# A change to a kernel

A Trainium2 kernel in Tile. Each change is traced through the code before it is run; then its result is given, and at the end why.

## The inputs

From the reference program:

~~~python
D_MODEL = 1024
BATCH = 1
SEQ = 1024
DEPTH = 2
CTX_LEN = 256
GRID_W = 64
HEAD_DIM = 64
D_MIX = D_MODEL
D_LRU = D_MIX // 2
LRU_BLOCKS = D_LRU // HEAD_DIM
LRU_BLOCK = D_LRU // LRU_BLOCKS
LRU_CONV_W = 4
LRU_PAD = (2, 1)
LRU_C = 8.0
GA_HEADS = D_MIX // 4 // HEAD_DIM
GA_KV = GA_HEADS // 2
WA_HEADS = D_MIX // 4 // HEAD_DIM
WA_KV = WA_HEADS // 2
WINDOW = 128
Q_BLOCK = 128
D_FF = 2816
FFN_CONV_W = 3
FFN_PAD = (1, 1)
ROPE_BASE = 10000.0
EPS = 1e-6
NEG_INF = -1e30
ATTN_SCALE = HEAD_DIM ** -0.5
IN_SPLITS = (D_LRU, D_LRU, GA_HEADS * HEAD_DIM, GA_KV * HEAD_DIM, GA_KV * HEAD_DIM,
             WA_HEADS * HEAD_DIM, WA_KV * HEAD_DIM, WA_KV * HEAD_DIM)
D_IN = sum(IN_SPLITS)
kernel_name = "hymba_style_rglru_gqa_swa_convffn_dit"
_drawn_inputs = setup_inputs
def setup_inputs(seed: int = 0) -> dict:
    key = jax.random.key(seed)
    ks = jax.random.split(key, 26)
    f32 = jnp.float32
    def nrm(k, shape, s):
        return jax.random.normal(k, shape, f32) * s
    u = jax.random.uniform(ks[12], (DEPTH, 2, D_LRU), f32, 0.9, 0.999)
    a0 = u ** (1.0 / LRU_C)
    lam = jnp.log(a0) - jnp.log1p(-a0)
    return {
        "x": nrm(ks[0], (BATCH, SEQ, D_MODEL), 1.0),
        "c": nrm(ks[1], (BATCH, D_MODEL), 1.0),
        "ctx": nrm(ks[2], (BATCH, CTX_LEN, D_MODEL), 1.0),
        "c_ctx": nrm(ks[3], (D_MODEL,), 1.0),
        "w_mod": nrm(ks[4], (DEPTH, D_MODEL, 6 * D_MODEL), 0.5 * D_MODEL ** -0.5),
        "b_mod": nrm(ks[5], (DEPTH, 6 * D_MODEL), 0.02),
        "norm1_g": 1.0 + nrm(ks[6], (DEPTH, D_MODEL), 0.05),
        "w_in": nrm(ks[7], (DEPTH, D_MODEL, D_IN), D_MODEL ** -0.5),
        "lru_conv_w": nrm(ks[8], (DEPTH, LRU_CONV_W, D_LRU), LRU_CONV_W ** -0.5),
        "lru_conv_b": nrm(ks[9], (DEPTH, D_LRU), 0.01),
        "lru_w_a": nrm(ks[10], (DEPTH, 2, LRU_BLOCKS, LRU_BLOCK, LRU_BLOCK), LRU_BLOCK ** -0.5),
        "lru_b_a": nrm(ks[11], (DEPTH, 2, D_LRU), 0.01),
        "lru_w_x": nrm(ks[13], (DEPTH, 2, LRU_BLOCKS, LRU_BLOCK, LRU_BLOCK), LRU_BLOCK ** -0.5),
        "lru_b_x": nrm(ks[14], (DEPTH, 2, D_LRU), 0.01),
        "lru_lam": lam,
        "ga_q_norm_g": 1.0 + nrm(ks[15], (DEPTH, HEAD_DIM), 0.05),
        "ga_k_norm_g": 1.0 + nrm(ks[16], (DEPTH, HEAD_DIM), 0.05),
        "wa_sink": nrm(ks[17], (DEPTH, WA_HEADS), 0.5),
        "w_out": nrm(ks[18], (DEPTH, D_MIX, D_MODEL), D_MIX ** -0.5),
        "norm2_g": 1.0 + nrm(ks[19], (DEPTH, D_MODEL), 0.05),
        "w_up": nrm(ks[20], (DEPTH, D_MODEL, 2 * D_FF), D_MODEL ** -0.5),
        "ffn_conv_w": nrm(ks[21], (DEPTH, FFN_CONV_W, 2 * D_FF), FFN_CONV_W ** -0.5),
        "ffn_conv_b": nrm(ks[22], (DEPTH, 2 * D_FF), 0.01),
        "w_down": nrm(ks[23], (DEPTH, D_FF, D_MODEL), D_FF ** -0.5),
        "final_norm_g": 1.0 + nrm(ks[24], (D_MODEL,), 0.05),
    }
def setup_inputs(seed=0):
    import zlib
    import numpy as np
    out = dict(_drawn_inputs(seed))
    spreads = {}
    factors = {'lru_b_a': 45.345,
     'lru_b_x': 24.375,
     'ga_q_norm_g': 8.0,
     'ga_k_norm_g': 8.0,
     'wa_sink': 64.0,
     'norm2_g': 3.007,
     'ffn_conv_b': 8.0}
    for name, (base, spread) in spreads.items():
        noise = np.random.default_rng([zlib.crc32(name.encode()), seed]).standard_normal(out[name].shape)
        drawn = base * np.exp(spread * noise) if base else spread * noise
        out[name] = jnp.asarray(drawn.astype(out[name].dtype))
    for name, factor in factors.items():
        out[name] = (out[name] * factor).astype(out[name].dtype)
    return out
~~~

## The kernel

This version passes the check below. Parts that the changes do not touch are left out, as marked.

~~~python
import math
from contextlib import ExitStack
import numpy as np
import concourse.bass as bass
import concourse.tile as tile
from concourse import mybir
F32 = mybir.dt.float32
F32R = mybir.dt.float32r
BF16 = mybir.dt.bfloat16
AF = mybir.ActivationFunctionType
OP = mybir.AluOpType
AX = mybir.AxisListType
P = 128
D = 1024
KT = D // P
SEQ = 1024
CTX = 256
TOK = SEQ + CTX
DEPTH = 2
HD = 64
DFF = 2816
NH = DFF // P
EPS = 1e-6
CHUNKS = {"c": (0, CTX), "A": (CTX, 512), "B": (CTX + 512, 512), "B0": (CTX + 512, 256), "B1": (CTX + 768, 256)}
PAD = 1288
PC, PL = 2, 260
NROW = 116
O_N1, O_N2, O_CW, O_CB, O_BA, O_BX, O_LAM, O_BM, O_FG = 0, 8, 16, 32, 36, 44, 52, 60, 108
SB0 = 16640
SB_END = 229368
class Region:
    def __init__(self, b, base, size):
        self.b, self.base, self.size, self.at = b, base, size, 0
    def take(self, name, shape, dtype=F32):
        t = self.b.sb(name, shape, dtype, self.base + self.at)
        n = int(np.prod(shape[1:])) * (2 if dtype == BF16 else 4)
        self.at += (n + 31) // 32 * 32
        assert self.at <= self.size, (name, self.at, self.size)
        return t
class Builder:
    def __init__(self, tc, io):
        self.tc, self.nc, self.io = tc, tc.nc, io
        self.n = 0
        self.ps_i = {}
    def sb(self, name, shape, dtype, off):
        self.n += 1
        return self.nc.alloc_sbuf_tensor_at(f"{name}_{self.n}", list(shape), dtype, offset=off).ap()
    def bank(self, ring):
        i = self.ps_i.get(ring, 0)
        self.ps_i[ring] = i + 1
        return self.banks[ring[i % len(ring)]]
    def act(self, out, in_, func=AF.Copy, **kw):
        return self.nc.scalar.activation(out, in_, func, **kw)
    def mm(self, out, lhsT, rhs, start, stop):
        return self.nc.tensor.matmul(out, lhsT, rhs, start=start, stop=stop)
    def tr(self, out, in_, n=P):
        return self.nc.tensor.transpose(out, in_, self.ident[:n, :n])
    def stt(self, out, in0, scalar, in1, op0, op1, eng=None):
        return (eng or self.nc.vector).scalar_tensor_tensor(out, in0, scalar, in1, op0=op0, op1=op1)
    def split(self, hi, lo, src, pool_lo=False):
        self.act(hi, src)
        if pool_lo:
            self.nc.gpsimd.tensor_tensor(lo, src, hi.bitcast(F32), op=OP.subtract)
        else:
            self.nc.vector.tensor_sub(lo, src, hi.bitcast(F32))
    def gemm(self, out, terms):
        n = len(terms) * 3
        i = 0
        for (wh, wl), (xh, xl) in terms:
            for a, b in ((wh, xh), (wh, xl), (wl, xh)):
                self.mm(out, a, b, i == 0, i == n - 1)
                i += 1
    def layout(self):
        at = SB0
        def reg(size):
            nonlocal at
            r = Region(self, at, size)
            at += size
            return r
        self.rc = reg(15840)
        self.A0 = at; at += 40 * 2048
        self.H0 = at; at += 8 * 5120
# ... lines 83 to 89 left out
    def wslot(self, off=None):
        if off is None:
            off = self.W0 + (self.w_i % 6) * 4096
            self.w_i += 1
        return self.sb("w", [P, 1024], F32R, off)
    def rawslot(self):
        t = self.sb("raw", [P, 1024], F32, self.R0 + (self.r_i % 2) * 4096)
        self.r_i += 1
        return t
    def weight(self, src, kk, n, offs=(None, None), pool_lo=True):
        raw = self.rawslot()
        self.nc.sync.dma_start(raw.rearrange("p (k n) -> p k n", k=kk), src)
        hi, lo = self.wslot(offs[0]), self.wslot(offs[1])
        self.split(hi, lo, raw, pool_lo=pool_lo)
        return hi.rearrange("p (k n) -> p k n", k=kk), lo.rearrange("p (k n) -> p k n", k=kk)
    def xtile(self, k, ch):
        if ch == "c":
            t = self.sb("ac", [P, 2, CTX], F32R, self.A0 + (32 + k) * 2048)
            return t[:, 0], t[:, 1]
        i = (0 if ch == "A" else 16) + 2 * k
        return tuple(self.sb("a", [P, 512], F32R, self.A0 + (i + j) * 2048) for j in range(2))
    def xlo(self, k, ch):
        if ch == "c":
            return self.A0 + (32 + k) * 2048 + 1024
        return self.A0 + ((0 if ch == "A" else 16) + 2 * k + 1) * 2048
    def new_x(self, chunks):
        return {ch: [self.xtile(k, ch) for k in range(KT)] for ch in chunks}
    def constants(self):
        nc, io, rc = self.nc, self.io, self.rc
        cst = self.sb("cst", [P, 516 + 128], F32, self.X0)
        nc.sync.dma_start(cst, io["cst"])
        self.ident = rc.take("ident", [P, P])
        nc.vector.tensor_copy(self.ident, cst[:, 0:128])
        self.identb = rc.take("identb", [P, P], BF16)
        nc.vector.tensor_copy(self.identb, cst[:, 0:128])
        self.masks = rc.take("masks", [P, 4, P], BF16)
        nc.vector.tensor_copy(self.masks.rearrange("p a b -> p (a b)"), cst[:, 128:640])
        self.bm = rc.take("bm", [P, 4])
        nc.vector.tensor_copy(self.bm, cst[:, 640:644])
        self.ones = rc.take("ones", [P, 1])
        nc.vector.memset(self.ones, 1.0)
        self.epsc = rc.take("epsc", [P, 1])
        nc.vector.memset(self.epsc, EPS)
        self.rope_at = rc.base + rc.at
        rc.take("rope", [P, 8, 2, HD])
        self.pcol = [rc.take("pcol", [P, NROW]) for _ in range(DEPTH)]
        self.fcol = [rc.take("fcol", [P, 4, 44]) for _ in range(DEPTH)]
        self.mod = [rc.take("mod", [P, 6, 2, KT]) for _ in range(DEPTH)]
        self.gs = [rc.take("gs", [P, 2, 2, KT]) for _ in range(DEPTH)]
        self.cond = rc.take("cond", [P, KT, 32])
        self.lcol = rc.take("lcol", [P, DEPTH, 4, 8])
        self.qkg = [rc.take("qkg", [P, 2, HD]) for _ in range(DEPTH)]
        self.sink = [rc.take("sink", [P, 4]) for _ in range(DEPTH)]
        self.small = [rc.take("small", [P, 60]) for _ in range(4)]
        self.mt = [rc.take("mt", [P, 32]) for _ in range(3)]
    def load_x(self, ch):
        nc, io = self.nc, self.io
        c0, n = CHUNKS[ch]
        src = io["ctx"][0] if ch == "c" else io["x"][0, c0 - CTX:c0 - CTX + n]
        o = self.A0 + {"A": 24, "B": 16, "c": 32}[ch] * 2048
        toks = []
        for b in range(n // P):
            t = self.sb("xt", [P, D], F32, o + b * 4096)
            nc.sync.dma_start(t, src[b * P:(b + 1) * P, :])
            toks.append(t)
        for k in range(KT):
            ps = self.bank((0, 1, 2, 3) if ch == "A" else (4, 5))
            for b, t in enumerate(toks):
                self.tr(ps[:, b * P:(b + 1) * P], t[:, k * P:(k + 1) * P])
            dst = self.h[k][:, c0:c0 + n]
            if k % 2:
                nc.vector.tensor_copy(dst, ps[:, :n])
            else:
                self.act(dst, ps[:, :n])
    def htiles(self):
        return [self.sb("h", [P, TOK], F32, self.H0 + k * 5120) for k in range(KT)]
    def load_rope(self):
        self.rope = self.sb("rope", [P, 8, 2, HD], F32, self.rope_at)
        self.nc.sync.dma_start(self.rope.rearrange("p t a d -> p t (a d)"),
                               self.io["rope"].rearrange("(t p) d -> p t d", p=P))
    def params_early(self):
        nc, io = self.nc, self.io
        craw = self.sb("craw", [16, P], F32, self.X0 + 4096)
        nc.sync.dma_start(craw[0:8], io["c"][0].rearrange("(k p) -> k p", p=P))
        nc.sync.dma_start(craw[8:16], io["c_ctx"].rearrange("(k p) -> k p", p=P))
        ps = self.bank((6,))
        self.tr(ps[:, :16], craw, 16)
        nc.vector.memset(self.cond, 0.0)
        self.act(self.cond[:, :, 0:2], ps[:, :16].rearrange("p (c k) -> p k c", c=2), AF.Silu)
    def params_load(self, l, o):
        nc, io = self.nc, self.io
        ra = self.sb("ra", [NROW, P], F32, o)
        rows = [(io["norm1_g"][l], O_N1, 8), (io["norm2_g"][l], O_N2, 8),
                (io["lru_conv_w"][l].rearrange("a b -> (a b)"), O_CW, 16),
                (io["lru_conv_b"][l], O_CB, 4),
                (io["lru_b_a"][l].rearrange("a b -> (a b)"), O_BA, 8),
                (io["lru_b_x"][l].rearrange("a b -> (a b)"), O_BX, 8),
                (io["lru_lam"][l].rearrange("a b -> (a b)"), O_LAM, 8),
                (io["b_mod"][l], O_BM, 48), (io["final_norm_g"], O_FG, 8)]
        for src, r, n in rows:
            nc.sync.dma_start(ra[r:r + n], src.rearrange("(k p) -> k p", p=P))
            yield
        rb = self.sb("rb", [88, 2, P], F32, o + 512)
        fw = io["ffn_conv_w"][l]
        nc.sync.dma_start(rb[:, 0], fw[0:2].rearrange("a (k p) -> (a k) p", p=P))
        nc.sync.dma_start(rb[0:44, 1], fw[2].rearrange("(k p) -> k p", p=P))
        nc.sync.dma_start(rb[44:88, 1], io["ffn_conv_b"][l].rearrange("(k p) -> k p", p=P))
        yield
        nc.sync.dma_start(self.qkg[l][:, 0], io["ga_q_norm_g"][l].partition_broadcast(P))
        nc.sync.dma_start(self.qkg[l][:, 1], io["ga_k_norm_g"][l].partition_broadcast(P))
        nc.sync.dma_start(self.sink[l], io["wa_sink"][l].partition_broadcast(P))
        yield
        ps = self.bank((4,))
        self.tr(ps[:, :NROW], ra, NROW)
        self.act(self.pcol[l], ps[:, :NROW])
        ps = self.bank((5,))
        for j in range(2):
            self.tr(ps[:, j * 88:(j + 1) * 88], rb[:, j], 88)
        self.act(self.fcol[l].rearrange("p a b -> p (a b)"), ps[:, :176])
        yield
    def lru_cols(self, l):
        nc = self.nc
        pc, lc = self.pcol[l], self.lcol[:, l]
        nc.vector.tensor_scalar(lc[:, 0:2].rearrange("p a b -> p (a b)"), pc[:, O_BA:O_BA + 16], 0.5, None,
                                op0=OP.mult)
        lam = pc[:, O_LAM:O_LAM + 8]
        s = self.small[3]
        e, z, z2, t, r = (s[:, 8 * i:8 * i + 8] for i in range(5))
# ... lines 218 to 220 left out
        self.act(e, e, AF.Exp)
        nc.vector.tensor_scalar(z, e, 2.0, None, op0=OP.add)
        nc.vector.reciprocal(z, z)
        nc.vector.tensor_tensor(z, z, e, op=OP.mult)
        nc.vector.tensor_tensor(z2, z, z, op=OP.mult)
        nc.vector.memset(t, 1.0 / 19.0)
        for n in range(17, 0, -2):
            nc.vector.tensor_tensor(t, t, z2, op=OP.mult)
            nc.vector.tensor_scalar(t, t, 1.0 / n, None, op0=OP.add)
        nc.vector.tensor_tensor(t, t, z, op=OP.mult)
        self.stt(t, t, 2.0, r, OP.mult, OP.add)
        nc.vector.tensor_scalar(lc[:, 2], t, 2.0, None, op0=OP.mult)
        nc.vector.tensor_scalar(lc[:, 3], t, -4.0, None, op0=OP.mult)
    def mod_step(self, l, step, raw=None):
        nc = self.nc
        j, k = divmod(step, KT)
        if raw is None:
            raw = self.rawslot()
        nc.sync.dma_start(raw, self.io["w_mod"][l][k * P:(k + 1) * P, j * D:(j + 1) * D])
        if k == 0:
            self.mod_ps = self.bank((7,))
        for g in range(4):
            self.nc.tensor.matmul(self.mod_ps[32 * g:32 * g + 32, :256], self.cond[:, k],
                                  raw[:, g * 256:(g + 1) * 256], start=(k == 0), stop=(k == KT - 1),
                                  tile_position=(0, 32 * g))
        if k < KT - 1:
            return
        s = self.sb("ms", [P, 256], F32, self.MS0)
        nc.vector.tensor_copy(s, self.mod_ps[:, :256])
        ps = self.bank((6,))
        for f in range(2):
            self.tr(ps[:, f * P:(f + 1) * P], s[:, f * P:(f + 1) * P])
        v = ps[:, :256].rearrange("p (f g c) -> p c g f", f=2, g=4)
        bm = self.pcol[l][:, O_BM + 8 * j:O_BM + 8 * j + 8].rearrange("p (g f) -> p g f", f=2)
        for c in range(2):
            nc.vector.tensor_tensor(self.mod[l][:, j, c].rearrange("p (g f) -> p g f", f=2), v[:, c], bm,
                                    op=OP.add)
        if j in (1, 4):
            w = 0 if j == 1 else 1
            g = self.pcol[l][:, (O_N1, O_N2)[w]:(O_N1, O_N2)[w] + 8]
            for c in range(2):
                self.stt(self.gs[l][:, w, c], self.mod[l][:, j, c], 1.0, g, OP.add, OP.mult)
    def mod_fill(self):
        for s in range(16, 48):
            self.mod_step(0, s, self.sb("mraw", [P, 1024], F32, self.X0 + 35872) if s < 32 else None)
            yield
    def rstd_from(self, out, v, t):
        nc = self.nc
        self.act(out, v, AF.Sqrt)
        nc.vector.reciprocal(out, out)
        nc.vector.tensor_tensor(t, out, out, op=OP.mult)
        nc.vector.tensor_tensor(t, t, v, op=OP.mult)
        nc.vector.tensor_scalar(t, t, -0.5, 1.5, op0=OP.mult, op1=OP.add)
        nc.vector.tensor_tensor(out, out, t, op=OP.mult)
    def stats_add(self, ch, k):
        nc = self.nc
        c0, n = CHUNKS[ch]
        src = self.h[k][:, c0:c0 + n]
        if k < 2:
            acc = self.sb("acc", [P, n], F32, self.T0 + 2048 * k)
            self.act(acc, src, AF.Square)
            self.acc = [acc] if k == 0 else self.acc + [acc]
        else:
            sq = self.sb("sq", [P, n], F32, self.T0 + 2048 * (2 + k % 3))
            self.act(sq, src, AF.Square)
            if k == 3:
                nc.gpsimd.tensor_tensor(self.acc[1], self.acc[1], sq, op=OP.add)
            else:
                nc.vector.tensor_add(self.acc[0], self.acc[0], sq)
            if k == 6:
                nc.vector.tensor_add(self.acc[0], self.acc[0], self.acc[1])
    def stats_fin(self, ch):
        nc = self.nc
        n = CHUNKS[ch][1]
        nb = n // P
        ps = self.bank((6,))
        for b in range(nb):
            self.mm(ps[:, b:b + 1], self.acc[0][:, b * P:(b + 1) * P], self.ones, True, True)
        s = self.small[{"A": 0, "B": 1, "c": 2, "B0": 1, "B1": 2}[ch]]
        v, y, t = s[:, 0:nb], s[:, 8:8 + nb], s[:, 16:16 + nb]
        nc.vector.tensor_scalar(v, ps[:, :nb], 1.0 / D, EPS, op0=OP.mult, op1=OP.add)
        self.rstd_from(y, v, t)
        return y
    def norm_apply(self, l, w, ch, x, y):
        nc = self.nc
        c0, n = CHUNKS[ch]
        c = 1 if ch == "c" else 0
        bc = self.bank((4, 5))
        for b in range(n // P):
            self.tr(bc[:, b * P:(b + 1) * P], y[:, b:b + 1].to_broadcast([P, P]))
        for k in range(KT):
            t = self.sb("nt", [P, n], F32, self.xlo(k, ch))
            sh = self.mod[l][:, 3 * w, c, k:k + 1]
            self.stt(t, self.h[k][:, c0:c0 + n], self.gs[l][:, w, c, k:k + 1], bc[:, :n], OP.mult, OP.mult)
            hi, lo = x[k]
            if k in (2, 5):
                self.act(t, t, AF.Identity, bias=sh)
                self.act(hi, t)
                nc.gpsimd.tensor_tensor(lo, t, hi.bitcast(F32), op=OP.subtract)
                continue
            self.act(hi, t, AF.Identity, bias=sh)
            self.stt(lo, t, sh, hi.bitcast(F32), OP.add, OP.subtract)
    def stats(self, ch):
        for k in range(KT):
            self.stats_add(ch, k)
        return self.stats_fin(ch)
    def norm(self, l, w, ch, x):
        self.norm_apply(l, w, ch, x, self.stats(ch))
    def load_bd(self, l):
        nc = self.nc
        bd = self.sb("bd", [P, 2, 2, 4, P], F32, self.H0 + 6 * 5120)
        nc.gpsimd.memset(bd, 0.0)
        for a, name in ((0, "lru_w_a"), (1, "lru_w_x")):
            for o in range(2):
                for d in range(2):
                    src = self.io[name][l, d].rearrange("(t o) c e -> o c t e", o=2)[o]
                    nc.sync.dma_start(bd[64 * o:64 * o + 64, a, d, :, 64 * o:64 * o + 64], src)
        self.bd = bd
    def proj(self, l, i, ch, x, w, ring):
        n = CHUNKS[ch][1]
        ps = self.bank(ring)
        self.gemm(ps[:, :n], [((w[0][:, k], w[1][:, k]), x[ch][k]) for k in range(KT)])
        return i, ch, ps[:, :n]
    def lru_evac(self, l, i, ch, ps):
        ct, gate = divmod(i, 2)
        c0, n = CHUNKS[ch]
        if not gate:
            r = self.lru_raw(ct)
            p0 = PC if ch == "c" else PL + c0 - CTX
            self.act(r[:, p0:p0 + n], ps)
        else:
            self.act(self.lru_gate(ct)[:, c0:c0 + n], ps, AF.Gelu_apprx_tanh)
    def lslot(self, i, w=TOK):
        return self.sb("lru", [P, w], F32, self.X0 + i * 5120 + (32 if i else 0))
    def lru_raw(self, ct):
        if ct not in self.raws:
            r = self.raws[ct] = self.lslot(0, PAD)
            for a, b in ((0, 2), (258, 260), (1284, 1286)):
                self.nc.gpsimd.memset(r[:, a:b], 0.0)
        return self.raws[ct]
    def lru_gate(self, ct):
        if ct not in self.gates:
            self.gates[ct] = self.lslot(2)
        return self.gates[ct]
    def lru_conv(self, l, ct):
        pc = self.pcol[l]
        r = self.raws[ct]
        u = self.lslot(1)
        cw = lambda i: pc[:, O_CW + 4 * i + ct:O_CW + 4 * i + ct + 1]
        for p0, c0, n in ((PC, 0, CTX), (PL, CTX, SEQ)):
            self.act(u[:, c0:c0 + n], r[:, p0:p0 + n], AF.Identity, bias=pc[:, O_CB + ct:O_CB + ct + 1],
                     scale=cw(2))
            for i, s in ((0, -2), (1, -1), (3, 1)):
                self.stt(u[:, c0:c0 + n], r[:, p0 + s:p0 + s + n], cw(i), u[:, c0:c0 + n], OP.mult, OP.add)
        return u
    def lru(self, l, ct, u):
# ... lines 377 to 379 left out
        for d in range(2):
            j = 4 * d + ct
            A, B, C = (self.lslot(3 + (self.lru_i + q) % 4) for q in range(3))
            self.lru_i += 3
            for dst, a in ((A, 0), (B, 1)):
                for ch in ("c", "A", "B"):
                    c0, n = CHUNKS[ch]
                    ps = self.bank((4, 5))
                    self.mm(ps[:, :n], self.bd[:, a, d, ct], u[:, c0:c0 + n], True, True)
                    self.act(dst[:, c0:c0 + n], ps[:, :n], AF.Tanh, scale=0.5, bias=lc[:, a, j:j + 1])
            self.act(C, A, AF.Tanh, scale=lc[:, 2, j:j + 1], bias=lc[:, 2, j:j + 1])
            self.act(A, A, AF.Exp, scale=lc[:, 3, j:j + 1], bias=lc[:, 3, j:j + 1])
            self.stt(C, A, 1.0, C, OP.add, OP.mult)
            nc.vector.tensor_scalar(A, C, -1.0, 1.0, op0=OP.mult, op1=OP.add)
            self.stt(C, A, 1.0, C, OP.add, OP.mult)
            self.act(C, C, AF.Sqrt, scale=0.25)
            self.stt(B, B, 1.0, u, OP.add, OP.mult)
            nc.vector.tensor_tensor(B, B, C, op=OP.mult)
            scan = nc.vector.tensor_tensor_scan
            if d == 0:
                scan(C, A, B, 0.0, OP.mult, OP.add)
            else:
                scan(C[:, :CTX][:, ::-1], A[:, :CTX][:, ::-1], B[:, :CTX][:, ::-1], 0.0, OP.mult, OP.add)
                scan(C[:, CTX:][:, ::-1], A[:, CTX:][:, ::-1], B[:, CTX:][:, ::-1], C[:, 0:1], OP.mult, OP.add)
            hs.append(C)
        self.hs = hs
    def lru_out(self, l, ct):
        nc = self.nc
        c0 = 0 if l < DEPTH - 1 else CTX
        hs = self.hs
        y = self.sb("ya", [P, TOK], F32, self.H0 + ct * 5120)
        nc.vector.tensor_add(y[:, c0:], hs[0][:, c0:], hs[1][:, c0:])
        nc.vector.tensor_mul(y[:, c0:], y[:, c0:], self.gates[ct][:, c0:])
        self.ya[ct] = y
    def lru_weight(self, l, i, pool_lo=True):
        win = self.io["w_in"][l].rearrange("(k p) n -> p k n", p=P)
        c = (i % 2) * 512 + (i // 2) * P
        return self.weight(win[:, :, c:c + P], 8, P, pool_lo=pool_lo)
    def first_weights(self, l):
        return {i: self.lru_weight(l, i, i > 0) for i in range(3)}
    def in_proj(self, l, x, wc, fillers):
        nc, io = self.nc, self.io
        need = l < DEPTH - 1
        win = io["w_in"][l].rearrange("(k p) n -> p k n", p=P)
        self.raws, self.gates, self.ya, self.lru_i = {}, {}, {}, 0
        def save(ks):
            c0 = 0 if need else CTX
            for k in ks:
                nc.sync.dma_start(self.hsp[k][:, c0:], self.h[k][:, c0:])
        save((6, 7))
        self.load_bd(l)
        wp = {}
        def load(grp):
            ex = {1: (self.X0, self.X0 + 35872), 3: (self.X0 + 10240, self.X0 + 14336)}
            wp[grp] = [self.weight(win[:, 4 * q:4 * q + 4, 1024 + 256 * grp:1280 + 256 * grp], 4, 256,
                                   ex[grp] if q and grp in ex else (None, None), pool_lo=grp != 1)
                       for q in range(2)]
        done = set()
        for ct in range(4):
            for i in (2 * ct, 2 * ct + 1):
                if i not in wc:
                    wc[i] = self.lru_weight(l, i)
                if i == 7:
                    load(0)
                for ch in ("A", "B", "c"):
                    if ch == "c" and i % 2 and not need:
                        continue
                    for i2 in ((0, 1, 2) if (i, ch) == (0, "A") else (i,)):
                        if (i2, ch) not in done:
                            done.add((i2, ch))
                            ps = self.proj(l, i2, ch, x, wc[i2], (i2,) if (i, ch) == (0, "A") else (3, 0, 1, 2))
                            if (ct, i2) == (0, 2):
# ... lines 452 to 454 left out
                    if ch != "B":
                        next(fillers, None)
                if i % 2 == 0:
                    u = self.lru_conv(l, ct)
# ... lines 459 to 463 left out
            if l == 0 and ct == 1:
                for _ in self.params_load(1, self.MS0):
                    pass
                self.lru_cols(1)
# ... lines 468 to 507 left out
        need = l < DEPTH - 1
# ... lines 509 to 529 left out
    def global_qk(self, l):
        self.RT, self.RN = self.X0 + 30208, 2
        self.rms_heads(l)
        qs = [(self.gq[t // 5][:, t % 5:t % 5 + n], t, n) for t, n in ((2, 2), (4, 1), (5, 2), (7, 2), (9, 1))]
        self.apply_rope([(self.gk[:, 2:6], 2, 4), (self.gk[:, 6:10], 6, 4)], 2)
        self.apply_rope(qs, 4)
# ... lines 536 to 549 left out
    def kv_prep(self, g, K, V, idx):
# ... lines 551 to 553 left out
        KA, KB = (self.sb("K", [P, TOK], F32R, ko + 5120 * j) for j in range(2))
# ... lines 555 to 573 left out
    def tt2(self, dtype=F32R):
        self.t2_i += 1
        return self.sb("t2", [P, 512], dtype, self.TT + 2048 * (self.t2_i % 2))
    def prologue(self, l, kind, g, q, ctxq, unit):
        nc = self.nc
        KA = unit["kv"][0]
# ... lines 580 to 583 left out
        QA, QB = (self.sb("Q", [P, 4, P], F32R, qo + 2048 * j) for j in range(2))
        Q = self.gq if kind == "g" else self.wq
# ... lines 586 to 592 left out
        ps = self.bank((6, 7))
# ... lines 594 to 641 left out
        ps = self.bank((6, 7))
# ... lines 643 to 647 left out
    def main(self, l, kind, g, q, ctxq, unit, mix, tick):
        nc = self.nc
        KA, KB, Vt = unit["kv"]
        QA, QB = unit["Q"]
# ... lines 652 to 663 left out
        O = self.bank((4, 5))
# ... lines 665 to 702 left out
    def finish(self, kind, g, q, ctxq, O, late, mix):
# ... lines 704 to 708 left out
        R = self.sb("R", [P, 256], F32, self.RY)
# ... lines 710 to 722 left out
    def attention_begin(self, l):
        need = l < DEPTH - 1
# ... lines 725 to 736 left out
        for kind in ("g", "w"):
            for g in range(2):
                qq = [(q, False) for q in range(4)]
                if need:
                    qq.insert(1, (0, True))
                self.units += [(kind, g, q, c) for q, c in qq]
        self.state = []
        self.preps = self.prep_all(l)
        self.ready = 0
        while self.ready < 1:
            next(self.preps)
    def prep_all(self, l):
        for un in self.units:
            kind, g, q, c = un
            idx = 2 * (kind == "w") + g
            if len(self.kvs) <= idx:
                K, V = (self.gk, self.gv) if kind == "g" else (self.wk, self.wv)
                yield from self.kv_prep(g, K, V, idx)
            unit = {"kv": self.kvs[idx]}
            self.state.append(unit)
            yield from self.prologue(l, kind, g, q, c, unit)
            self.ready += 1
            yield
    def attention(self, l, mix):
        units = self.units
        self.RT, self.RN = self.A0 + 30 * 2048, 2
        side = iter(())
        steps = 9
        def tick(left):
            i = self.cur
            next(side, None)
            if self.ready >= min(i + 3, len(units)):
                return
            need = (i + 2 - self.ready) * steps - self.done
            if i + 2 < len(units) and units[i + 1][:2] != units[i][:2]:
                need += 4
            for _ in range(max(2, -(-need // (left + 1)))):
                if self.ready >= min(i + 3, len(units)):
                    return
                r = self.ready
                with self.tc.high_priority(200):
                    next(self.preps, None)
                self.done = 0 if self.ready > r else self.done + 1
        self.done = 0
        for i, un in enumerate(units):
            self.cur = i
            while self.ready <= i:
                next(self.preps)
                self.done = 0
            self.main(l, *un, self.state[i], mix, tick)
            if i < 4:
                self.mix_lru(l, i, mix)
            if i == 4:
                side = self.load_window(l)
            if i == len(units) // 2 - 3:
                for _ in side:
                    pass
        for _ in self.pend:
            pass
    def mix_lru(self, l, ct, mix):
        for ch in mix:
            c0, n = CHUNKS[ch]
            hi, lo = mix[ch][ct]
            self.split(hi, lo, self.ya[ct][:, c0:c0 + n])
    def load_window(self, l):
        nc = self.nc
        need = l < DEPTH - 1
        hs = lambda i, shape: self.sb("wq", shape, F32, self.H0 + i * 5120)
        self.wq = [hs(0, [P, 5, 256]), hs(1, [P, 5, 256])]
        self.wk, self.wv = hs(2, [P, 10, P]), hs(3, [P, 10, P])
        q0 = 0 if need else 2
        nc.sync.dma_start(self.wk, self.wsp[1, :, :, 0:P].rearrange("t p n -> p t n"))
        nc.sync.dma_start(self.wv, self.wsp[1, :, :, P:].rearrange("t p n -> p t n"))
        nc.sync.dma_start(self.wq[0][:, q0:], self.wsp[0, q0:5].rearrange("t p n -> p t n"))
        nc.sync.dma_start(self.wq[1], self.wsp[0, 5:].rearrange("t p n -> p t n"))
        yield
        for w in ((self.wk[:, 2:6], 2, 4), (self.wk[:, 6:10], 6, 4)):
            self.apply_rope([w], 2)
            yield
        for t, n in ((2, 2), (4, 1), (5, 2), (7, 2), (9, 1)):
            self.apply_rope([(self.wq[t // 5][:, t % 5:t % 5 + n], t, n)], 4)
            yield
    def out_proj(self, l, mix, chunks):
        nc, io = self.nc, self.io
        wout = io["w_out"][l].rearrange("(k p) n -> p k n", p=P)
        c0 = 0 if "c" in chunks else CTX
        self.h = self.htiles()
        for k in range(KT):
            nc.sync.dma_start(self.h[k][:, c0:], self.hsp[k][:, c0:])
        def one(n, ch, w):
            c0, m = CHUNKS[ch]
            ps = self.bank((0, 1, 2, 3))[:, :m]
            self.gemm(ps, [((w[0][:, k], w[1][:, k]), mix[ch][k]) for k in range(KT)])
            hv = self.h[n][:, c0:c0 + m]
            self.stt(hv, ps, self.mod[l][:, 2, 1 if ch == "c" else 0, n:n + 1], hv, OP.mult, OP.add)
        for n in range(5):
            w = self.weight(wout[:, :, n * P:(n + 1) * P], 8, P, pool_lo=n > 1)
            for ch in chunks:
                one(n, ch, w)
        ws = [self.weight(wout[:, :, n * P:(n + 1) * P], 8, P,
                          tuple(self.X0 + 4096 * (2 * (n - 5) + j) for j in range(2))) for n in range(5, 8)]
        x = self.new_x(chunks)
        for ch in chunks:
            for n in range(5, 8):
                one(n, ch, ws[n - 5])
            self.norm(l, 1, ch, x[ch])
        return x
    def ffn(self, l, x, chunks, fillers):
        nc, io = self.nc, self.io
        cs = "c" in chunks
        wup = io["w_up"][l].rearrange("(k p) n -> p k n", p=P)
        wdn = io["w_down"][l]
        fc = self.fcol[l]
        X = self.X0
        raws = [self.sb("fr", [P, PAD], F32, X + (4 + j) * 5152) for j in range(2)]
        for r in raws:
            for a, b in ((0, 2), (258, 260), (1284, 1286)):
                nc.gpsimd.memset(r[:, a:b], 0.0)
        a0 = PC if cs else PL
        a1 = PL + SEQ
        order = ("A", "B", "c") if cs else ("A", "B")
        ys, cv = {}, {}
        def fetch(j, z):
            if z < 2:
                t = z * NH + j
                return self.weight(wup[:, :, t * P:(t + 1) * P], 8, P)
            raw = self.rawslot()
            nc.sync.dma_start(raw, wdn[j * P:(j + 1) * P, :])
            hi, lo = self.wslot(), self.wslot()
            self.split(hi, lo, raw, pool_lo=True)
            return hi, lo
        stages = [(j, z) for j in range(NH) for z in (0, 1)]
        for j in range(NH - 3):
            stages.insert(3 * j + 4, (j, 2))
        stages += [(j, 2) for j in range(NH - 3, NH)]
        got = {}
        def weights(j, z):
            i = stages.index((j, z))
            for s in stages[i:i + 2]:
                if s not in got:
                    got[s] = fetch(*s)
            return got[j, z]
        def up(j, z):
            wh, wl = weights(j, z)
            for ch in order:
                c0, n = CHUNKS[ch]
                ps = self.bank((0, 1, 2, 3))[:, :n]
                self.gemm(ps, [((wh[:, k], wl[:, k]), x[ch][k]) for k in range(KT)])
                p0 = PC if ch == "c" else PL + c0 - CTX
                self.act(raws[z][:, p0:p0 + n], ps)
        def conv(j, z):
            t = z * NH + j
            c = self.sb("cv", [P, PAD], F32, X + (6 + z) * 5152)
            r = raws[z]
            self.act(c[:, a0:a1], r[:, a0:a1], AF.Identity, scale=fc[:, 1, t:t + 1], bias=fc[:, 3, t:t + 1])
            self.stt(c[:, a0:a1], r[:, a0 - 1:a1 - 1], fc[:, 0, t:t + 1], c[:, a0:a1], OP.mult, OP.add)
            self.stt(c[:, a0:a1], r[:, a0 + 1:a1 + 1], fc[:, 2, t:t + 1], c[:, a0:a1], OP.mult, OP.add)
            cv[j, z] = c[:, a0:a1]
            if z == 0:
                self.act(cv[j, 0], cv[j, 0], AF.Silu)
                return
            g = cv[j, 0]
            nc.vector.tensor_mul(g, g, cv[j, 1])
            yo = X + 2 * (j % 2) * 5152 if j < NH - 1 else self.A0 + 32 * 2048
            yh, yl = (self.sb("y", [P, PAD], F32R, yo + q * 5152) for q in range(2))
            self.split(yh[:, a0:a1], yl[:, a0:a1], g)
            ys[j] = (yh, yl)
        def add(ps, n, ch):
            c0, m = CHUNKS[ch]
            hv = self.h[n][:, c0:c0 + m]
            self.stt(hv, ps, self.mod[l][:, 5, 1 if ch == "c" else 0, n:n + 1], hv, OP.mult, OP.add)
        def term(j, n, ch):
            c0, m = CHUNKS[ch]
            p0 = PC if ch == "c" else PL + c0 - CTX
            hi, lo = got[j, 2]
            yh, yl = ys[j]
            return (hi[:, n * P:(n + 1) * P], lo[:, n * P:(n + 1) * P]), (yh[:, p0:p0 + m], yl[:, p0:p0 + m])
        def down(js, parts, ring, after=None):
            for j in js:
                weights(j, 2)
            for ch in parts:
                for n in range(KT):
                    ps = self.bank(ring[ch] if after else ring)[:, :CHUNKS[ch][1]]
                    self.gemm(ps, [term(j, n, ch) for j in js])
                    add(ps, n, ch)
                if after is not None:
                    after(ch)
        for j in range(NH):
            up(j, 0)
            next(fillers, None)
            conv(j, 0)
            up(j, 1)
            next(fillers, None)
            if j == NH - 2:
                next(fillers, None)
            if j == NH - 1:
                conv(j, 1)
            if 0 < j < NH - 2:
                down((j - 1,), order, (4, 5, 6))
            if j < NH - 1:
                conv(j, 1)
        down((NH - 3,), order, (0, 1, 2, 3, 4, 5))
        ring = {ch: (3, 7) if ch == "c" else (0, 1, 2, 3, 7) for ch in CHUNKS}
        return lambda after: down((NH - 2, NH - 1), order if cs else ("A", "B0", "B1"), ring, after)
    def final(self, ch):
        nc = self.nc
        c0, n = CHUNKS[ch]
        t0 = c0 // P - 2
        fg = self.pcol[0]
        hg = []
        for k in range(KT):
            self.stats_add(ch, k)
            t = self.sb("hg", [P, 512], F32, self.A0 + 2048 * (k + (0 if ch == "A" else 8)) + (1024 if ch == "B1" else 0))
            t = t[:, :n]
            self.act(t, self.h[k][:, c0:c0 + n], AF.Copy, scale=fg[:, O_FG + k:O_FG + k + 1])
            hg.append(t)
        out = [self.sb("ot", [P, D], F32, self.A0 + 2048 * (16 + 2 * (t0 + b))) for b in range(n // P)]
        for half in range(2):
            for b in range(n // P):
                ps = self.bank((4, 5, 7))
                for q in range(4):
                    self.tr(ps[:, q * P:(q + 1) * P], hg[4 * half + q][:, b * P:(b + 1) * P])
                self.act(out[b][:, half * 512:half * 512 + 512], ps)
        y = self.stats_fin(ch)
        for b in range(n // P):
            o = out[b]
            nc.vector.tensor_scalar(o, o, y[:, b:b + 1], None, op0=OP.mult)
            r0 = c0 - CTX + b * P
            nc.sync.dma_start(self.io["out"][0, r0:r0 + P, :], o)
    def build(self, ctx):
        tc, nc, io = self.tc, self.nc, self.io
        pp = ctx.enter_context(tc.tile_pool(name="ps", bufs=1, space=bass.MemoryType.PSUM))
        self.banks = [pp.tile([P, 512], F32, name=f"bank{i}", tag=f"bank{i}") for i in range(8)]
        self.hsp = nc.dram_tensor("h_spill", [KT, P, TOK], F32).ap()
        self.wsp = nc.dram_tensor("w_spill", [2, 10, P, 256], F32).ap()
        self.layout()
        self.constants()
        self.mr = [self.rc.take("mr", [P, 4, 2], F32R) for _ in range(3)]
        self.MS0 = self.rc.base + self.rc.at
        self.rc.at += 2048
        assert self.rc.at <= self.rc.size, self.rc.at
        self.T0 = self.X0 + 30944
        self.params_early()
        self.h = self.htiles()
        self.load_x("A")
        for k in range(KT):
            self.stats_add("A", k)
        loads = self.params_load(0, self.X0 + 4608)
        for s in range(16):
            next(loads, None)
            next(loads, None)
            if s == 7:
                for _ in loads:
                    pass
            self.mod_step(0, s, self.sb("mraw", [P, 1024], F32, self.X0 + 8704 + 4096 * (s % 5)))
            if s == 8:
                y = self.stats_fin("A")
            if s == 7:
                self.lru_cols(0)
        first = self.first_weights(0)
        x = self.new_x(("A", "B", "c"))
        self.norm_apply(0, 0, "A", x["A"], y)
        self.load_x("B")
        self.norm(0, 0, "B", x["B"])
        self.load_x("c")
        self.norm(0, 0, "c", x["c"])
        self.load_rope()
        for l in range(DEPTH):
            need = l < DEPTH - 1
            chunks = ("A", "B", "c") if need else ("A", "B")
            if l:
                first = self.first_weights(l)
            self.in_proj(l, x, first, self.mod_fill() if l == 0 else iter(()))
            mix = self.new_x(chunks)
            self.attention(l, mix)
            rope = self.sb("mraw", [P, 1024], F32, self.rope_at)
            x = self.out_proj(l, mix, chunks)
            fill = (self.mod_step(l + 1, s, rope) for s in range(48)) if need else iter(())
            last = self.ffn(l, x, chunks, fill)
            for _ in fill:
                pass
            if need:
                x = self.new_x(("A", "B", "c"))
                last(lambda ch: self.norm(l + 1, 0, ch, x[ch]))
                self.load_rope()
            else:
                last(lambda ch: self.final(ch))
def host_constants():
    cst = np.zeros((P, 644), np.float32)
    cst[:, :128] = np.eye(P, dtype=np.float32)
    r, c = np.meshgrid(np.arange(P), np.arange(P), indexing="ij")
    neg = np.float32(-1e30)
    cst[:, 128:256] = np.where(c > r, neg, np.float32(0))
    cst[:, 256:512] = neg
    cst[:, 512:640] = np.where(c < r, neg, np.float32(0))
    for i in range(4):
        cst[2 * i:2 * i + 2, 640 + i] = 1
    inv = np.float32(10000.0) ** (-np.arange(16, dtype=np.float32) / np.float32(16))
    t = np.arange(SEQ)
    row, col = (t // 64).astype(np.float32), (t % 64).astype(np.float32)
    ang = np.concatenate([row[:, None] * inv, col[:, None] * inv], -1).astype(np.float32)
    co, si = np.cos(ang), np.sin(ang)
    rope = np.concatenate([co, co, -si, si], -1).astype(np.float32)
    return {"cst": cst, "rope": rope}
_INS = ["x", "c", "ctx", "c_ctx", "w_mod", "b_mod", "norm1_g", "w_in", "lru_conv_w", "lru_conv_b", "lru_w_a",
        "lru_b_a", "lru_w_x", "lru_b_x", "lru_lam", "ga_q_norm_g", "ga_k_norm_g", "wa_sink", "w_out", "norm2_g",
        "w_up", "ffn_conv_w", "ffn_conv_b", "w_down", "final_norm_g"]
def kernel(**inputs):
    import concourse.bacc as bacc
    from concourse.bass_utils import run_bass_kernel_spmd
    nc = bacc.Bacc("TRN2", target_bir_lowering=False, num_devices=1)
    arrays, io = {}, {}
    for name, a in [(n, inputs[n]) for n in _INS] + list(host_constants().items()):
        a = np.ascontiguousarray(a)
        arrays[f"in_{name}"] = a
        io[name] = nc.dram_tensor(f"in_{name}", a.shape, mybir.dt.from_np(a.dtype), kind="ExternalInput").ap()
    io["out"] = nc.dram_tensor("out_0", (1, SEQ, D), F32, kind="ExternalOutput").ap()
# ... lines 1054 to 1058 left out
~~~

## The check

Each version is built for the chip and then run in the instruction-level simulator with its race detector on. The run must end, and the outputs must be finite and agree with the reference within bounds. A version can fail by a data race, a semaphore race, a deadlock, NaN or inf, wrong values, a read of memory that it has not written, or a refusal by the build. The simulator fills memory that was never written with NaN and refuses most reads of bytes that still belong to an earlier tile. Tile gives a tile its slot at its first write; tiles of one tag take their slots in the order in which the code first writes them, while other ready work may be reordered; a deadlock over slots is found when the kernel is built.

## Change 1, to the kernel above

~~~diff
--- before.py
+++ after.py
@@ -128,6 +128,8 @@
         nc.vector.tensor_copy(self.bm, cst[:, 640:644])
         self.ones = rc.take("ones", [P, 1])
         nc.vector.memset(self.ones, 1.0)
+        self.ones32 = rc.take("ones32", [P, 32])
+        nc.vector.memset(self.ones32, 1.0)
         self.epsc = rc.take("epsc", [P, 1])
         nc.vector.memset(self.epsc, EPS)
         self.rope_at = rc.base + rc.at
@@ -260,6 +262,59 @@
             g = self.pcol[l][:, (O_N1, O_N2)[w]:(O_N1, O_N2)[w] + 8]
             for c in range(2):
                 self.stt(self.gs[l][:, w, c], self.mod[l][:, j, c], 1.0, g, OP.add, OP.mult)
+    def mod_rows(self, l):
+        nc = self.nc
+        pc = self.pcol[l]
+        todo, raws = [], {}
+        for j in range(6):
+            cs = range(2 if j < 2 or l < DEPTH - 1 else 1)
+            w = 512 // len(cs)
+            todo += [(j, cs, w, c0, k) for c0 in range(0, D, w) for k in range(KT)]
+        def load(i):
+            if i >= len(todo):
+                return
+            j, cs, w, c0, k = todo[i]
+            o = ((self.MS0, self.rope_at + 2048) if len(cs) == 1 else (self.MS0, self.MS0 + 1024))[i % 2]
+            raws[i] = self.sb("mraw", [P, w], F32, o)
+            nc.sync.dma_start(raws[i], self.io["w_mod"][l][k * P:(k + 1) * P, j * D + c0:j * D + c0 + w])
+        load(0)
+        load(1)
+        for i, (j, cs, w, c0, k) in enumerate(todo):
+            yield
+            raw = raws.pop(i)
+            if k == 0:
+                acc = [self.sb("macc", [P, w], F32, self.rope_at + 1024 * c) for c in cs]
+            for c in cs:
+                col = self.cond[:, k, c:c + 1]
+                if k == 0:
+                    nc.vector.tensor_scalar(acc[c], raw, col, None, op0=OP.mult)
+                else:
+                    self.stt(acc[c], raw, col, acc[c], OP.mult, OP.add)
+            load(i + 2)
+            if k < KT - 1:
+                continue
+            yield
+            ng = w // P
+            ps = self.bank((7,))
+            for c in cs:
+                for g in range(4):
+                    o = (g % ng) * P
+                    nc.tensor.matmul(ps[32 * g:32 * g + 32, c * P:(c + 1) * P], self.ones32,
+                                     acc[c][:, o:o + P], start=True, stop=True, tile_position=(0, 32 * g))
+            s = self.sb("ms", [P, 256], F32, self.rope_at)[:, :P * len(cs)]
+            nc.vector.tensor_copy(s, ps[:, :P * len(cs)])
+            yield
+            ps = self.bank((7,))
+            n0 = c0 // P
+            for c in cs:
+                self.tr(ps[:, c * P:(c + 1) * P], s[:, c * P:(c + 1) * P])
+            for c in cs:
+                v = ps[:, c * P:(c + 1) * P].rearrange("p (g r) -> p r g", g=4)[:, 0, :ng]
+                m = self.mod[l][:, j, c, n0:n0 + ng]
+                nc.vector.tensor_tensor(m, v, pc[:, O_BM + 8 * j + n0:O_BM + 8 * j + n0 + ng], op=OP.add)
+                if j in (1, 4):
+                    q = (O_N1 if j == 1 else O_N2) + n0
+                    self.stt(self.gs[l][:, j // 4, c, n0:n0 + ng], m, 1.0, pc[:, q:q + ng], OP.add, OP.mult)
     def mod_fill(self):
         for s in range(16, 48):
             self.mod_step(0, s, self.sb("mraw", [P, 1024], F32, self.X0 + 35872) if s < 32 else None)
@@ -283,7 +338,7 @@
         else:
             sq = self.sb("sq", [P, n], F32, self.T0 + 2048 * (2 + k % 3))
             self.act(sq, src, AF.Square)
-            if k == 3:
+            if k in (3, 5):
                 nc.gpsimd.tensor_tensor(self.acc[1], self.acc[1], sq, op=OP.add)
             else:
                 nc.vector.tensor_add(self.acc[0], self.acc[0], sq)
@@ -919,16 +974,14 @@
                     ps = self.bank(ring[ch] if after else ring)[:, :CHUNKS[ch][1]]
                     self.gemm(ps, [term(j, n, ch) for j in js])
                     add(ps, n, ch)
+                    if n in (1, 4, 7):
+                        next(fillers, None)
                 if after is not None:
                     after(ch)
         for j in range(NH):
             up(j, 0)
-            next(fillers, None)
             conv(j, 0)
             up(j, 1)
-            next(fillers, None)
-            if j == NH - 2:
-                next(fillers, None)
             if j == NH - 1:
                 conv(j, 1)
             if 0 < j < NH - 2:
@@ -1009,9 +1062,8 @@
             self.in_proj(l, x, first, self.mod_fill() if l == 0 else iter(()))
             mix = self.new_x(chunks)
             self.attention(l, mix)
-            rope = self.sb("mraw", [P, 1024], F32, self.rope_at)
             x = self.out_proj(l, mix, chunks)
-            fill = (self.mod_step(l + 1, s, rope) for s in range(48)) if need else iter(())
+            fill = self.mod_rows(l + 1) if need else iter(())
             last = self.ffn(l, x, chunks, fill)
             for _ in fill:
                 pass
~~~

### Trace

1. Hunks in order.
- `constants`: new `ones32` [P,32] fp32, 128 bytes in region `rc`, written by a vector memset. It shifts `rope_at`, `MS0` and later takes by 128.
- New generator `mod_rows`: weights are loaded to `MS0`, `MS0+1024` or `rope_at+2048`; `macc` sits at `rope_at+1024*c`, `ms` at `rope_at`; PSUM bank 7; it writes `mod[l]` and `gs[l]`.
- `stats_add`: k=5 now adds into `acc[1]` on GpSimd.
- `down`: `next(fillers)` at n = 1, 4, 7; the three calls in the j loop go.
- `build`: the `rope`-aliased `mraw` goes; `fill = mod_rows(l+1)`.

2. Does `rc` (15840 bytes) still fit? Bytes with 32-byte rounding: ident 512, identb 256, masks 1024, bm 32, ones 32, epsc 32, rope 4096 (5984); pcol 2×480 (6944); fcol 2×704 (8352); mod 2×384 (9120); gs 2×128 (9376); cond 1024 (10400); lcol 256 (10656); qkg 2×512 (11680); sink 2×32 (11744); small 4×256 (12768); mt 3×128 (13152); mr 3×32 (13248); MS0 area 2048 (15296). With `ones32` the total is 15424, under 15840. Any takes in the unprinted parts of `layout` or the attention code cannot be counted; 416 bytes remain.

3. The list `todo`, for l=1 only. `l < DEPTH - 1` is false, so j=0,1 have cs={0,1}, w=256, 4×8=32 items each; j=2..5 have cs={0}, w=512, 16 items each. That gives 128 items in 16 groups, and 128+2×16=160 yields. `down` supplies 3 chunks × 3 = 9 calls. The loop runs it for j=1..19 (171 calls), so the generator is exhausted during j=18 (17×9=153, 18×9=162). Code after the last yield runs on call 161. All that `mod_rows` writes of `mod[1]` and `gs[1]` is thus written before `last(...)` calls `norm(l + 1, 0, ...)`. Later calls return None, and `for _ in fill` is empty.

4. Byte layout. For w=256, raw is 1024 bytes at `MS0` or `MS0+1024`; acc[0] is rope 0..1023 and acc[1] rope 1024..2047. For w=512, raw is 2048 bytes at `MS0` (exactly its 2048) or rope 2048..4095; acc[0] is rope 0..2047. All stay inside the 4096 rope bytes.

5. Does a load clobber an unread raw? In steady state `load(i + 2)` is traced after the reads of raw i and takes the same parity slot. The change of width needs numbers. Item 62 is at `MS0`, item 63 at `MS0+1024`. Both were loaded earlier: 63 by `load(i + 2)` at i=61. At i=62, after the reads of raw 62, `load(64)` runs with `len(cs) == 1`, parity 0, so o=`MS0`, w=512 fp32: bytes `MS0`..`MS0+2047`. That covers `MS0+1024`..`MS0+2047`, where raw 63 lies, and raw 63 is not read until i=63, after the next `yield`. The reads are `self.stt(acc[c], raw, col, acc[c], ...)` for j=1, c0=768, k=7. They go through the name `mraw` of item 63, over bytes that the DMA of item 64 was traced to write in between under a new name.

6. What the machine does with that. Each `sb` call makes a distinct tensor at a fixed offset. The passing kernel reuses bytes under new names everywhere (`rawslot`, `wslot`), which is safe only if accesses to overlapping bytes follow trace order. Then the order is: DMA 63, DMA 64, read of raw 63. The read finds columns 256..511 of item 64, `w_mod[1][0:128, 2304:2560]`, in place of `w_mod[1][896:1024, 1792:2048]`. The bytes belong to another tile when read under the name of item 63. No line in between reloads item 63. If the simulator's ownership check refuses this read, the run stops there. If the read went through, one of eight K terms of the layer-1 scale for features 768..1023 would be wrong by about 0.6×sqrt(128)×0.0156×sqrt(2) ≈ 0.15, for both c. That would be a visible error in `gs[1][:, 0]`.

7. The other half of the transition. At i=63, `load(65)` goes to `rope_at+2048`, which is unused while w=256, and does not touch acc[0] or acc[1]. No second clash. At the end `load(128)` and `load(129)` return at the guard.

8. Items 0 to 62, which come earlier. `load(0)` and `load(1)` are traced at the first `next`, inside `down` at j=1, after attention has finished with rope and after `params_load(1, self.MS0)`. At k=0, `tensor_scalar` writes all of each new `macc` before `stt` reads it. `col = cond[:, k, c:c+1]` holds silu(cond[k×128+p]) on partition p, written in `params_early`, and matches raw row p. All operands are SBUF fp32 from partition 0, so the two inputs start in one quadrant.

9. The partition sum. lhsT `ones32` is [128,32] and rhs is [128,128]. The output has 32 partitions at 32g, which matches `tile_position=(0, 32 * g)`. Each matmul has start and stop set. The Trainium skill ("PSUM — Partial Sum Buffer") states that the first-matmul flag clears bits, not data, so c=1 leaves the columns of c=0 intact. The four writes are column tiles of one row tile, on different quadrants. All 128 partitions × `P*len(cs)` columns are written before `tensor_copy(s, ps[...])`.

10. `ms` over `macc`. `s` overwrites rope 0..1023 (or 0..511) after the matmuls that read acc are traced. The transposes read `s` after one more yield, still within item k=7, and before the next group's `macc` is first written. The order closes. In between, `down` uses banks 4–6, so bank 7 is not shared; the final ring with bank 7 comes after exhaustion.

11. Indices. `s[32g+r, cP+f]` = sum for feature c0+(g%ng)×128+f. After the transpose `ps[f, cP+32g+r]`; `[:, 0, :ng]` picks groups 0..ng−1, stored at `mod[:, j, c, n0+g]` with bias column `O_BM+8j+n0+g`. The layout agrees with the old `(g f)` index of 256g+128f. `j // 4` gives 0 for j=1 and 1 for j=4.

12. Unwritten c=1 entries for j≥2 in layer 1: `out_proj`, the second norm and `add` run chunks A, B, B0, B1 with c=0 only. Chunk c reads j=0 and `gs[:, 0, 1]`, both written.

13. `stats_add`: acc[0] takes k=0,2,4,6,7; acc[1] takes 1,3,5 and is folded in at k=6, after the k=5 add. `sq` slots for k=2..7 are 4,2,3,4,2,3, as before. The GpSimd add uses the same partitions as its previous add. The sum is complete.

14. Weighing. Space, operands, PSUM use, indices and the statistics hunk close. One fault stands, certain on every schedule that follows trace order: `load(64)` overwrites raw 63 before its read. A wrong-value result would follow only if that read were allowed, and a race report only if overlapping names were unordered. The forecast is a refused read of bytes held by another tile at item 63, with wrong values second.

Verdict before the run: it reads memory that it has not written, or goes out of bounds (chance of passing: 4 in 100).

### Result

The version read memory that it had not written, or went out of bounds.

~~~text
RuntimeError: Attempt to read data for sbuf tensor mraw_1249_9790 (id: 1254) accessed memory that's potentially conflicting with
  - mraw_1250_9806 (line 47, 
~~~

## Trying a fix

Step 5 found it. The reader's tensor, `mraw_1249_9790` (id 1254), is raw 63; the conflicting `mraw_1250_9806` is item 64. The list is cut at "line 47,". Item 64 needs an even slot disjoint from every odd slot, so odd raws belong at `rope_at + 2048` for both widths.

~~~diff
--- before.py
+++ after.py
@@ -275,5 +275,5 @@
                 return
             j, cs, w, c0, k = todo[i]
-            o = ((self.MS0, self.rope_at + 2048) if len(cs) == 1 else (self.MS0, self.MS0 + 1024))[i % 2]
+            o = (self.MS0, self.rope_at + 2048)[i % 2]
             raws[i] = self.sb("mraw", [P, w], F32, o)
             nc.sync.dma_start(raws[i], self.io["w_mod"][l][k * P:(k + 1) * P, j * D + c0:j * D + c0 + w])
~~~

Even raws now occupy at most `MS0` to `MS0+2047`, odd raws rope bytes 2048 to 4095, and the accumulators and `ms` rope bytes 0 to 2047. `load(64)` replaces raw 62, already read; `load(65)` replaces raw 63 after item 63 reads it. No space is added. The remaining risk is in items 64 to 127, which the stopped run never reached: single-condition indexing, their PSUM reads and the layer-1 values. Their indices and order close on paper. Chance of passing: 90 in 100.

The patched version passed the check.

The run confirms that the refused read was the only fault the check sees: all 128 items now run, with values within bounds; the patched version was not run on a chip. The patch cures the fault. Both parities keep their prefetch distance of two items, so no overlap and no part of the change is given up. No run tested the `k in (3, 5)` hunk alone.

## Why change 1 failed

The deciding rule is shown by the refusal itself: most reads of a tensor placed by offset are refused while any byte that the read covers was last written by a tensor of another name. Two items are always in flight in `mod_rows`, so `load(i + 2)` may reuse the slot of item i, already read, but must stay clear of the slot of item i+1, which is loaded and not yet read.

Before the change, the layer-1 fill used one `rope` tensor, and each `mod_step` loaded it and read it in its own matmuls before the next step's load, so no unread tile lay under a load.

A chip would be harmed too (not run): in the order the code is written, the term of rows 896..1023 would use `w_mod[1][0:128, 2304:2560]`, which spoils the layer-1 scale of features 768..1023.

The trace in hindsight. Step 5 decided it, and it holds. The totals recount as given: 15424 bytes, 128 items, 160 yields, exhaustion on call 161.

Step 6 assumed that overlapping names follow trace order and left open whether the read is refused; the message settles the refusal, ahead of wrong values. Step 2 could not count takes in left-out lines; the build succeeded, so `rc` fits. Steps 7 to 13 agree with the patched version, which keeps those lines apart from where odd narrow loads go; that pass holds for the simulator only. The trace named no second fault, and the run showed none.

To carry over. When a prefetch alternates between hand-placed slots and the tile width or slot pair changes along the loop, write out the byte ranges of the items on both sides of the change. No load, wide or narrow, may cover a byte of a tile that is loaded and still to be read.
